# A change to a kernel

A Trainium2 kernel in raw Bass. Each change is traced through the code before it is run; then its result is given, and at the end why.

## The inputs

From the reference program:

~~~python
D_MODEL = 1024
BATCH = 1
SEQ = 256
DEPTH = 1
DEC_BATCH = 8
DEC_SEQ = 4
PAST_LEN = 2048
PAGE_SIZE = 128
D_MIX = D_MODEL
D_RET = D_MIX // 2
D_MOBA = D_MIX - D_RET
RET_HEADS = 4
RET_DK = D_RET // RET_HEADS
RET_DV = D_RET // RET_HEADS
RET_CHUNK = 128
MOBA_HEADS = 8
MOBA_HD = D_MOBA // MOBA_HEADS
MOBA_BLOCK = 256
MOBA_TOPK = 3
MOBA_Q_BLOCK = 64
N_EXPERTS = 32
TOP_K = 4
D_FF = D_MODEL
SWIGLU_LIMIT = 7.0
SWIGLU_ALPHA = 1.702
ROPE_BASE = 10000.0
EPS = 1e-5
D_IN = 4 * D_RET + 3 * D_MOBA
SPLIT_POINTS = (D_RET, 2 * D_RET, 3 * D_RET, 4 * D_RET, 4 * D_RET + D_MOBA, 4 * D_RET + 2 * D_MOBA)
NEG = -1e30
kernel_name = 'hymba_retention_moba_moe_step'
_drawn_inputs = setup_inputs
def setup_inputs(seed: int = 0) -> dict:
    key = jax.random.key(seed)
    ks = jax.random.split(key, 18)
    f32 = jnp.float32
    n_pages = PAST_LEN // PAGE_SIZE
    n_used = DEC_BATCH * n_pages
    n_phys = n_used + n_used // 4
    def nrm(k, shape, s):
        return jax.random.normal(k, shape, f32) * s
    return {
        'x_prompt': nrm(ks[0], (BATCH, SEQ, D_MODEL), 1.0),
        'x_sample': nrm(ks[1], (DEC_BATCH, DEC_SEQ, D_MODEL), 1.0),
        'cache_k': nrm(ks[2], (DEPTH, n_phys, PAGE_SIZE, MOBA_HEADS, MOBA_HD), 1.0),
        'cache_v': nrm(ks[3], (DEPTH, n_phys, PAGE_SIZE, MOBA_HEADS, MOBA_HD), 1.0),
        'state_ret': nrm(ks[4], (DEPTH, DEC_BATCH, RET_HEADS, RET_DK, RET_DV), 0.3),
        'page_table': jax.random.permutation(ks[5], n_phys)[:n_used].reshape(DEC_BATCH, n_pages).astype(jnp.int32),
        'norm1_g': 1.0 + nrm(ks[6], (DEPTH, D_MODEL), 0.02),
        'w_in': nrm(ks[7], (DEPTH, D_MODEL, D_IN), D_MODEL ** -0.5),
        'ret_norm_g': 1.0 + nrm(ks[8], (DEPTH, D_RET), 0.02),
        'w_out': nrm(ks[9], (DEPTH, D_MIX, D_MODEL), D_MIX ** -0.5),
        'norm2_g': 1.0 + nrm(ks[10], (DEPTH, D_MODEL), 0.02),
        'router_w': nrm(ks[11], (DEPTH, D_MODEL, N_EXPERTS), D_MODEL ** -0.5),
        'router_b': nrm(ks[12], (DEPTH, N_EXPERTS), 0.01),
        'w_gate_up': nrm(ks[13], (DEPTH, N_EXPERTS, D_MODEL, 2 * D_FF), D_MODEL ** -0.5),
        'b_gate_up': nrm(ks[14], (DEPTH, N_EXPERTS, 2 * D_FF), 0.01),
        'w_down': nrm(ks[15], (DEPTH, N_EXPERTS, D_FF, D_MODEL), D_FF ** -0.5),
        'b_down': nrm(ks[16], (DEPTH, N_EXPERTS, D_MODEL), 0.01),
        'final_norm_g': 1.0 + nrm(ks[17], (D_MODEL,), 0.02),
    }
def setup_inputs(seed=0):
    import zlib
    import numpy as np
    out = dict(_drawn_inputs(seed))
    spreads = {}
    factors = {'b_gate_up': 8.0, 'b_down': 8.0, 'final_norm_g': 2.853}
    for name, (base, spread) in spreads.items():
        noise = np.random.default_rng([zlib.crc32(name.encode()), seed]).standard_normal(out[name].shape)
        drawn = base * np.exp(spread * noise) if base else spread * noise
        out[name] = __import__('jax').numpy.asarray(drawn.astype(out[name].dtype))
    for name, factor in factors.items():
        out[name] = (out[name] * factor).astype(out[name].dtype)
    return out
~~~

## The kernel

This version passes the check below. Parts that the changes do not touch are left out, as marked.

~~~python
from contextlib import ExitStack
import numpy as np
import concourse.bass as bass
from concourse import mybir
F32 = mybir.dt.float32
I32 = mybir.dt.int32
U32 = mybir.dt.uint32
ALU = mybir.AluOpType
ACT = mybir.ActivationFunctionType
AXX = mybir.AxisListType.X
P = 128
D = 1024
KC = D // P
LP = 256
NS = 32
SEQS = 8
PAGES = 16
TILES = 3
TOK = LP + NS
COLS = (P, P, NS)
E = 32
F2 = 2048
SLOTS = 64
PAIRS = E // 2
ROUNDS = -(-TOK // SLOTS)
EXTRA = 18
RING = 9
WSLOT = 4096
PLACE = (7, 0, 6, 4, 5, 3, 1, 2)
PARTS = 6
TAIL_BANKS = ((3, 4), (6, 7))
LAST_PAIR = (0, 1, 2, 3, 6, 7, 8, 9, 4, 5, 10, 11)
BIG = 1.0e4
NEG = -1.0e30
EPS = 1e-5
RH = 4
MH = 8
SCALE = 64 ** -0.5
KSCALE = 128 ** -0.5
LIMIT = 7.0
ALPHA = 1.702
LOGITS = (4, 6, 4)
HEADS0 = (0, 2, 4, 6, 1, 3, 5, 7)
HEADS1 = (0, 2, 1, 3, 4, 6, 5, 7)
GAMMA = [1.0 - 2.0 ** (-5 - h) for h in range(RH)]
def shape_constants():
    parts = []
    def put(name, a):
        full = np.zeros((P, a.shape[1]), np.float32)
        full[: a.shape[0]] = a
        parts.append((name, full))
# ... lines 52 to 91 left out
    put("before8", np.tile(np.tril(np.ones((8, 8)), -1).reshape(1, 64), (P, 1)))
    put("valid", valid)
    first_late = sum(a.shape[1] for _, a in parts)
    put("iota", np.tile(np.arange(ROUNDS * SLOTS, dtype=np.float32), (P, 1)))
    put("earlier", np.triu(np.ones((P, P)), 1))
    put("ones", np.ones((P, P)))
    put("expert", np.tile(np.eye(E), (P // E, 1)))
# ... lines 99 to 104 left out
    def __init__(self, banks, full, empty):
        self.banks, self.full, self.empty, self.n, self.base = banks, full, empty, 0, 0
    def bank(self):
        return self.banks[self.n % 2]
    def wait_empty(self, pe):
        if self.n >= 2:
            pe.wait_ge(self.empty, self.base + (self.n - 1))
    def filled(self, instruction):
        instruction.then_inc(self.full, 1)
        self.n += 1
        return self.n
    def wait_full(self, eng):
        eng.wait_ge(self.full, self.base + (self.n + 1))
    def emptied(self, instruction):
        instruction.then_inc(self.empty, 1)
        self.n += 1
        return self.n
    def loop(self, base):
        self.base = base
    def leave(self, passes, per_pass):
        self.base = 0
        self.n += (passes - 1) * per_pass
def build_kernel(nc, t, table, outs):
    with ExitStack() as ctx:
        def sem(name):
            return ctx.enter_context(nc.semaphore(name))
        ncols = table["late"][0]
        late_cols = sum(c for _, c in table.values()) - ncols
        WORDS = 53176
        arena = ctx.enter_context(nc.sbuf_tensor("arena", [P, WORDS], F32))
        psum = ctx.enter_context(nc.psum_tensor("psum", [P, 8, 512], F32))
        def at(start, *dims):
            flat = arena[:, start:start + int(np.prod(dims))]
            if len(dims) == 1:
                return flat
            names = "abcd"[:len(dims)]
            return flat.rearrange(f"p ({' '.join(names)}) -> p {' '.join(names)}",
                                  **dict(zip(names, dims)))
        win = at(0, 3, KC, 512)
        state = at(12288, SEQS, RH, P)
        DN = 16384
# ... lines 146 to 155 left out
        KV = DN + 8192
        C0 = KV + 8192
        consts = at(C0, ncols)
        def const(name):
            a, n = table[name]
            return consts[:, a:a + n]
# ... lines 162 to 167 left out
        LT = cur
# ... lines 169 to 174 left out
        def v_raw(n):
            home = KV + 4096 * (n % 3) if n % 3 < 2 else 12288 if n < 6 else 0
            return at(home, 4, 2 * 512)
        k_raw = at(KV, 4, 4 * 512)
        HT = cur; cur += 2304
        h_t = at(HT, KC, TOK)
        Z = cur; cur += 4608
# ... lines 182 to 187 left out
        SR = cur; cur += 4096
        s_raw = at(SR, 2, PAGES * P)
        Q = cur; cur += 3328
# ... lines 191 to 193 left out
        MX = cur; cur += 2304
# ... lines 195 to 202 left out
        PT = cur; cur += 1024
# ... lines 204 to 207 left out
        SLOT_AT = [WSLOT * place for place in PLACE] + [Q]
# ... lines 209 to 243 left out
        def token_sum(tile):
            a, b = TAIL_BANKS[tile]
            return psum[:, a:b + 1, :]
# ... lines 247 to 255 left out
        RW = C0 + table["cos"][0]
# ... lines 257 to 262 left out
        before = at(RW + 154, 2, 64)
# ... lines 264 to 270 left out
        def late_const(name):
            return at(late_at[name], table[name][1])
        iota, earlier = late_const("iota"), late_const("earlier")
# ... lines 274 to 287 left out
        BLOCKS = [4, 5, 6, 0, 1, 2, 3]
        SLOT = [0, 1, 2, 0, 1, 2, 0]
# ... lines 290 to 314 left out
        sig_ready, var_ready, std_ready, ret_ready = map(sem, (
            "sig_ready", "var_ready", "std_ready", "ret_ready"))
        wo_full, y_zero, y_ready, y_std, y_rstd, hn_ready = map(sem, (
            "wo_full", "y_zero", "y_ready", "y_std", "y_rstd", "hn_ready"))
        lg_full, d4_ready, e4_ready, gates_ready, rank_full = map(sem, (
            "lg_full", "d4_ready", "e4_ready", "gates_ready", "rank_full"))
# ... lines 321 to 338 left out
        def wait_all(engine, marks):
            for semaphore, value in marks:
                engine.wait_ge(semaphore, value)
        def extra_pairs(engine):
            engine.wait_ge(over_ready, 1)
            return engine.value_load(n_over_i[0:1, 0:1], min_val=0, max_val=EXTRA)
        K_UNITS = 2 * PAGES
        V_SETS = PAGES
        UNITS_IN = (3, 3, 3, 3, 3, 4, 3, 3, 4, 3, 0, 0, 0, 0)
        assert sum(UNITS_IN) == K_UNITS
        @block.tensor
        def _(pe):
            A = Ring((0, 1), a_full, a_empty)
            V = Ring((2, 3), d_full, d_empty)
            mm, tr = nc.tensor.matmul, nc.tensor.transpose
            def transposes(ring, blocks, rows=P):
                ring.wait_empty(pe)
                b = ring.bank()
                col = 0
                for src in blocks:
                    m = src.shape[1]
                    last = tr(psum[0:m, b, col:col + rows], src, ident[0:rows, 0:rows])
                    col += rows
                return ring.filled(last)
            def evacuated(marks):
                for ring, n in marks:
                    pe.wait_ge(ring.empty, n)
            pe.sem_inc(u_read, 1)
            def stay_awake(bank, times):
                for _ in range(times):
                    mm(psum[:, bank, :].rearrange("p (a b) -> p a b", a=4), ident,
                       ident.unsqueeze(1).broadcast_to([P, 4, P]), start=True, stop=True)
            pe.wait_ge(consts_in, 16)
            stay_awake(5, 2)
            pe.wait_ge(gains_in, 64)
            V.wait_empty(pe)
# ... lines 375 to 378 left out
            for tile in range(2):
                stay_awake(5, 2)
                pe.wait_ge(x_in[tile], 16)
                for ring, k0 in ((A, 0), (V, 4)):
                    n = transposes(ring, [x_sb[:, tile, k * P:(k + 1) * P] for k in range(k0, k0 + 4)])
            stay_awake(5, 2)
            pe.wait_ge(x_scaled, 1)
            n_x = transposes(A, [x_sb[0:NS, 2, k * P:(k + 1) * P] for k in range(KC)], NS)
            pe.wait_ge(a_empty, n_x)
            pe.wait_ge(d_empty, V.n)
            def sample_part(b):
                pe.wait_ge(win_in[b % 3], 16 * (b // 3 + 1))
                w = win[:, b % 3]
                A.wait_empty(pe)
                for k in range(KC):
                    for j in range(4):
                        last = mm(psum[NS * j:NS * (j + 1), A.bank(), 0:P],
                                  h_t[:, k, LP:TOK], w[:, k, j * P:(j + 1) * P],
                                  start=k == 0, stop=k == KC - 1)
                return A.filled(last)
# ... lines 399 to 428 left out
            def slot_transposes(slot):
                return [transposes(A, [z[0:COLS[tile], slot, tile, c * P:(c + 1) * P] for c in range(4)],
                                   COLS[tile]) for tile in range(TILES)]
            q_bank = A.bank()
            stay_awake(5, 2)
            mark["q_sample"] = (a_full, sample_part(0), q_bank)
            prompt_part(0, 0)
# ... lines 436 to 467 left out
            mark["z4"] = [(a_empty, n_rk)]
            def p_transposes(v):
                g, q = v // 4, v % 4
                pe.wait_ge(probs_ready, g + 1)
                n = transposes(A, [s_raw[:, g, 512 * q + 256 * x + r:512 * q + 256 * (x + 1):2]
                                   for x in range(2) for r in range(2)])
                mark[f"pt{v}"] = (a_full, n)
                return n
            def own_transposes(g):
                pe.wait_ge(own_probs, g + 1)
                V.wait_empty(pe)
                tr(psum[0:NS, V.bank(), 0:P], own_s[:, g, :], ident)
                pe.wait_ge(o_recip, g + 1)
                for s in range(4):
                    last = mm(psum[NS * s:NS * (s + 1), V.bank(), P:P + 1], ident[:, s::4], sm[:, g, 50:51],
                              start=True, stop=True)
                return V.filled(last)
            def values(v, n_pt, n_own=None):
                g, q = v // 4, v % 4
                pe.wait_ge(a_empty, n_pt)
                if q == 0:
                    pe.wait_ge(s_evac, 8)
                    pe.wait_ge(d_empty, n_own)
                    pe.wait_ge(mvs_ready, 1)
                    for s in range(4):
                        mm(psum[NS * s:NS * (s + 1), 6 + g, :], pt_own[0:NS, g, s::4],
                           mv_s[0:NS, :], start=True, stop=False, skip_group_check=True)
                for x in range(2):
                    n = 2 * v + x
                    pe.wait_ge(v_in[n % 3], 64 * (n // 3 + 1))
                    for r in range(2):
                        for s in range(4):
                            j = 2 * x + r
                            last = mm(psum[NS * s:NS * (s + 1), 6 + g, :],
                                      pt_sb[:, v % 2, j * P + s:(j + 1) * P:4],
                                      v_raw(n)[:, s, 512 * r:512 * (r + 1)], start=False,
                                      stop=q == 3 and j == 3, skip_group_check=True)
                    last.then_inc(v_used, 1)
            def o_transposes(g):
                pe.wait_ge(o_norm, g + 1)
                n = transposes(V, [o_sb[g][:, c * P:(c + 1) * P] for c in range(4)])
                mark[f"o_t{g}"] = (d_full, n)
# ... lines 510 to 513 left out
            mark["z5"] = [(a_empty, n_rv)]
            pt = p_transposes(0)
            po = own_transposes(0)
            for u in range(6):
# ... lines 518 to 525 left out
                V.filled(last)
            values(0, pt, po)
            prompt_part(6, 0)
            pt = p_transposes(1)
            values(1, pt)
            prompt_part(6, 1)
            n_rg = sample_part(6)
            mark["block6"] = (a_full, A.n)
            mark["z6"] = [(a_empty, n_rg)]
            pt = p_transposes(2)
            values(2, pt)
            pe.wait_ge(p_probs, 1)
            for u in range(6):
# ... lines 539 to 569 left out
            mark["ret_t"] = [(A.full, A.n), (V.full, V.n)]
            pt = p_transposes(3)
            values(3, pt)
            evacuated(rt)
            sc = []
# ... lines 575 to 586 left out
            for tile, ring in ((0, A), (1, V)):
# ... lines 588 to 592 left out
                if tile == 0:
                    n_st1 = n
                    mark["st1"] = (a_empty, n)
            pt = p_transposes(4)
            values(4, pt, po)
            o_transposes(0)
            pt = p_transposes(5)
            def output_part(tile, half, bank, chunks):
                for k in chunks:
                    last = mm(psum[:, bank, :], mix_t[:, k, tile * P:(tile + 1) * P],
                              win[:, (7 + half) % 3, k, :], start=k == 4, stop=k == 3,
                              skip_group_check=True)
                return last
            def output_sample(half):
                A.wait_empty(pe)
                for k in range(KC):
                    for j in range(4):
                        last = mm(psum[NS * j:NS * (j + 1), A.bank(), 0:P], mix_t[:, k, LP:TOK],
                                  win[:, (7 + half) % 3, k, j * P:(j + 1) * P],
                                  start=k == 0, stop=k == KC - 1)
                mark[f"w_out_s{half}"] = (a_empty, A.filled(last))
            def retention_output(tile):
                A.wait_empty(pe)
                for h in range(RH):
                    o = psum[:, A.bank(), h * P:(h + 1) * P]
                    last = mm(o, sc_p[:, tile, h, :], z_rv[:, tile, h * P:(h + 1) * P],
                              start=True, stop=tile == 0, skip_group_check=True)
                    if tile == 1:
                        last = mm(o, qd_t[:, h, :], st1[:, h, :], start=False, stop=True,
                                  skip_group_check=True)
                mark["ret_out"] = (a_empty, A.filled(last))
            def sample_retention_output():
                A.wait_empty(pe)
                o = [psum[NS * h:NS * (h + 1), A.bank(), 0:P] for h in range(RH)]
                for h in range(RH):
                    mm(o[h], sc_s[0:NS, h, :], z_rv[0:NS, 2, h * P:(h + 1) * P],
                       start=True, stop=False, skip_group_check=True)
                for s in range(SEQS):
                    for h in range(RH):
                        last = mm(o[h], qdm_flat[:, h, NS * s:NS * (s + 1)], state[:, s, h, :],
                                  start=False, stop=s == SEQS - 1, skip_group_check=True)
                A.filled(last)
            pe.wait_ge(d_empty, sc[2])
            pe.wait_ge(state_in, 16)
            sample_retention_output()
            values(5, pt)
            def sample_state(h):
                pe.wait_ge(vblk_ready, h + 1)
                for half in range(2):
                    V.wait_empty(pe)
                    last = mm(psum[:, V.bank(), :], k_dec[0:NS, 2, h, :],
                              v_blk[0:NS, 4 * half:4 * half + 4, :], start=True, stop=True)
                    V.filled(last)
                mark[f"vblk{h}"] = (V.full, V.n)
            attention, retention = range(4, 8), range(4)
            pe.wait_ge(s_evac, 8)
            evacuated(prompt_mix)
            pe.wait_ge(win_in[1], 16 * 3)
            sample_state(0)
            pt = p_transposes(6)
            values(6, pt)
            sample_state(1)
            output_part(0, 0, 4, attention)
            pe.wait_ge(a_empty, n_st1)
            retention_output(0)
            retention_output(1)
            pe.wait_ge(own_ready, 1)
            output_part(1, 0, 5, attention)
            sample_state(2)
            pe.wait_ge(o_norm, 1)
            pe.wait_ge(win_in[2], 16 * 3)
            output_part(0, 1, 6, attention)
            sample_state(3)
            pt = p_transposes(7)
            values(7, pt)
            pe.wait_ge(ret_ready, 1)
            ret_mix = []
            for tile, ring in ((0, A), (1, V), (2, A)):
                r = COLS[tile]
                ret_mix.append((ring, transposes(ring, [tmp[0:r, tile, c, :] for c in range(4)], r)))
            mark["ret_mix"] = [(r.full, n) for r, n in ret_mix]
            o_transposes(1)
            def logits(tile):
                w = COLS[tile]
                for k in range(KC):
                    last = mm(psum[0:w, LOGITS[tile], E * tile:E * (tile + 1)], h2_t[:, k, tile * P:tile * P + w],
                              rw[:, k, :], start=k == 0, stop=k == KC - 1)
                return last
            def norm_transposes(tile):
                for ring, k0 in ((A, 0), (V, 4)):
                    transposes(ring, [hn[:, tile, k * P:(k + 1) * P] for k in range(k0, k0 + 4)])
            evacuated(ret_mix[:1])
            output_part(0, 0, 4, retention).then_inc(wo_full, 1)
            output_part(0, 1, 6, retention).then_inc(wo_full, 1)
            pe.wait_ge(a_empty, A.n)
            pe.wait_ge(d_empty, V.n)
            output_sample(0)
            output_sample(1)
            output_part(1, 0, 5, retention).then_inc(wo_full, 1)
            output_part(1, 1, 7, attention)
            output_part(1, 1, 7, retention).then_inc(wo_full, 1)
            mark["w_out"] = (wo_full, 4)
            pe.wait_ge(hn_ready, 1)
            norm_transposes(0)
            n_0 = (A.n, V.n)
            pe.wait_ge(hn_ready, 2)
            n_2 = transposes(A, [hn[0:NS, 2, k * P:(k + 1) * P] for k in range(KC)], NS)
            pe.wait_ge(a_empty, n_0[0])
            pe.wait_ge(d_empty, n_0[1])
            pe.wait_ge(router_in, 32)
            logits(0)
            pe.wait_ge(hn_ready, 3)
            norm_transposes(1)
            pe.wait_ge(a_empty, n_2)
            logits(2).then_inc(lg_full, 1)
            stay_awake(7, 1)
            pe.wait_ge(a_empty, A.n)
            pe.wait_ge(d_empty, V.n)
            logits(1).then_inc(lg_full, 1)
            pe.wait_ge(late_in, 48)
            def count(tile, lhs, src, **flags):
                return mm(psum[:, 5, E * tile:E * (tile + 1)], lhs, picked[:, src, :],
                          skip_group_check=True, **flags)
            pe.wait_ge(picked_ready, 2)
            count(0, earlier, 0, start=True, stop=True)
            count(1, ones, 0, start=False, stop=False)
            count(2, ones, 0, start=False, stop=False)
            count(2, earlier, 2, start=False, stop=False)
            pe.wait_ge(picked_ready, 3)
            count(1, earlier, 1, start=False, stop=True)
            count(2, ones, 1, start=False, stop=True).then_inc(rank_full, 1)
            for tile in range(TILES):
                last = mm(psum[:, 0, 0:E], ones, picked[:, tile, :], start=tile == 0, stop=tile == TILES - 1)
            last.then_inc(rank_full, 1)
            def gather(n, kk):
                pe.wait_ge(sel_ready, n + 1)
                for m in range(2):
                    for bank in range(2):
                        cols = slice(512 * bank + 256 * kk + m, 512 * bank + 256 * (kk + 1), 2)
                        o = psum[:, 6 + bank, P * (2 * kk + m):P * (2 * kk + m + 1)]
                        for tile in range(2):
                            mm(o, hn[:, tile, cols], sel[:, tile].rearrange("p a b -> p (a b)"),
                               start=tile == 0, stop=False, skip_group_check=True)
                    for bank in range(2):
                        cols = slice(512 * bank + 256 * kk + m, 512 * bank + 256 * (kk + 1), 2)
                        o = psum[:, 6 + bank, P * (2 * kk + m):P * (2 * kk + m + 1)]
                        rows = slice(NS * bank, NS * (bank + 1))
                        last = mm(o, hn[rows, 2, cols], sel[rows, 2].rearrange("p a b -> p (a b)"),
                                  start=False, stop=True, skip_group_check=True)
                if kk == 1:
                    last.then_inc(xt_full, 1)
            def combine(m, units):
                for u in units:
                    tile, half = u // 2, u % 2
                    if u >= 2:
                        pe.wait_ge(comb_added, m * 5 + (u - 1))
                    if u < 4:
                        last = mm(psum[:, 3 + half, :], sgt[:, P * tile:P * (tile + 1)],
                                  out2[:, 512 * half:512 * (half + 1)], start=True, stop=True)
                    else:
                        for j in range(4):
                            last = mm(psum[NS * j:NS * (j + 1), 3, 0:256], sgt[:, 2 * P:2 * P + NS],
                                      out2[:, 256 * j:256 * (j + 1)], start=True, stop=True)
                    last.then_inc(comb_full, 1)
            def bias(n, e):
                pe.wait_ge(u_read, n * 2 + (e + 1))
                for b, g in ((0, 0), (1, 1), (0, 1), (1, 0)):
                    mm(psum[64 * g:64 * (g + 1), b, :], esel[E * b:E * (b + 1), e, :],
                       bgu[E * b:E * (b + 1), g, :], start=True, stop=False, skip_group_check=True)
            def turn_a(n, e):
                pe.wait_ge(a_ready, n * 2 + (e + 1))
                for m in range(4):
                    last = tr(psum[:, 5, P * m:P * (m + 1)], a_sb[:, m::4], ident)
                last.then_inc(at_full, 1)
            def place_y(m, halves):
                pe.wait_ge(sgt_ready, m + 1)
                pe.wait_ge(comb_added, m * 5)
                for tile, half in halves:
                    mm(psum[:, TAIL_BANKS[tile][half], :], ident, y[:, tile, 512 * half:512 * (half + 1)],
                       start=True, stop=False, skip_group_check=True)
                mm(psum[:, 0, 0:256], ident, y_quarters, start=True, stop=False, skip_group_check=True)
# ... lines 774 to 778 left out
                def token_tile(tile, half):
                    return mm(psum[:, TAIL_BANKS[tile][half], :], sgt[:, P * tile:P * (tile + 1)],
                              out2[:, 512 * half:512 * (half + 1)], start=False, stop=True,
                              skip_group_check=True)
# ... lines 783 to 843 left out
            def last_pair(n, landed):
# ... lines 845 to 899 left out
                down(1, 1)
            stay_awake(V.bank(), 1)
            pe.wait_ge(hn_copied, 1)
            gather(0, 0)
# ... lines 904 to 907 left out
            last.then_inc(gt_full, 1)
            stay_awake(4, 2)
            pe.wait_ge(bias_in, 48)
            pe.sem_inc(out_ready, 1)
            pe.sem_inc(sgt_full, 1)
            def in_turn(i, half):
                return lambda part: ((12 * half + part) % RING, i * 64 + 16 * ((12 * half + part) // RING + 1))
            def in_extra(n):
                return lambda part: (part % RING, n * 32 + (16 * (part // RING) - 144)) if part % RING < 3 else \
                    (part, n * 16 + 96)
# ... lines 918 to 936 left out
        def _(act):
            A = Ring((0, 1), a_full, a_empty)
            chain = [0]
            def link(ins):
                chain[0] += 1
                ins.then_inc(act_step, 1)
                act.wait_ge(act_step, chain[0])
            def copy(out, in_, scale=1.0):
                return nc.scalar.activation(out, in_, ACT.Copy, scale=scale)
            def evacuate(out, rows=P, width=512):
                A.wait_full(act)
                A.emptied(copy(out, psum[0:rows, A.bank(), 0:width]))
            def evacuate_sample(out):
                A.wait_full(act)
                for j in range(4):
                    ins = copy(out[:, P * j:P * (j + 1)], psum[NS * j:NS * (j + 1), A.bank(), 0:P])
                A.emptied(ins)
            def evacuate_scaled(dst, w, tile, chunks, gains):
                A.wait_full(act)
                for n, k in enumerate(chunks):
                    ins = copy(dst[:, k, tile * P:tile * P + w],
                               psum[:, A.bank(), n * w:(n + 1) * w], scale=gains[:, k:k + 1])
                A.emptied(ins)
            def evacuate_t(dst, tile):
                w = COLS[tile]
                A.wait_full(act)
                A.emptied(copy(dst[:, 0:4, tile * P:tile * P + w],
                               psum[:, A.bank(), 0:4 * w].rearrange("p (c w) -> p c w", c=4)))
            act.wait_ge(zeroed, 1)
            act.wait_ge(consts_in, 16)
            def square(tile):
                r = COLS[tile]
                act.wait_ge(x_in[tile], 16)
                link(nc.scalar.activation(at(MX, D)[0:r], x_sb[0:r, tile, :], ACT.Square,
                                          accum_out=stat[0:r, tile:tile + 1]))
            def square_root(tiles):
                nc.scalar.activation(stat[:, 3 + tiles.start:3 + tiles.stop], stat[:, tiles], ACT.Sqrt,
                                     scale=1.0 / D, bias=const("eps")).then_inc(x_rms, 1)
# ... lines 975 to 987 left out
            def evacuate_block(dst, tile=0):
                A.wait_full(act)
                A.emptied(copy(dst[:, tile, :], psum[:, A.bank(), :], scale=stat[:, 6 + tile:7 + tile]))
            def evacuate_scores(n):
                act.wait_ge(k_scored, 4 * n + 4)
                copy(s_raw[:, n // 4, 512 * (n % 4):512 * (n % 4 + 1)], psum[:, (4, 6)[n % 2], :])\
                    .then_inc(s_evac, 1)
            def probabilities(g):
                act.wait_ge(soft_bias, g + 1)
                for b in range(8):
                    s = s_raw[:, g, 256 * b:256 * (b + 1)]
                    ins = nc.scalar.activation(s, s, ACT.Exp, bias=sm[:, g, 24 + b:25 + b],
                                               scale=SCALE, accum_out=sm[:, g, 40 + b:41 + b])
                ins.then_inc(probs_ready, 1)
                nc.scalar.activation(own_s[:, g, :], own_s[:, g, :], ACT.Exp,
                                     bias=sm[:, g, 32:33], scale=SCALE,
                                     accum_out=sm[:, g, 48:49]).then_inc(own_probs, 1)
            def evacuate_pt(v):
                if v >= 2:
                    act.wait_ge(v_used, 2 * (v - 1))
                evacuate(pt_sb[:, v % 2, :])
# ... lines 1009 to 1036 left out
            act.wait_ge(a_empty, A.n)
            copy(mv_s[0:NS, :], z[0:NS, 2, 2, :]).then_inc(mvs_ready, 1)
            evacuate_block(z[:, 0])
            evacuate_scores(4)
            evacuate_block(z[:, 0], 1)
            evacuate_scores(5)
            evacuate_sample(z[0:NS, 0, 2, :])
            act.wait_ge(mk_stored, 32)
            evacuate_block(z[:, 1])
            evacuate_scores(6)
            evacuate_block(z[:, 1], 1)
            evacuate_scores(7)
            evacuate_sample(z[0:NS, 1, 2, :])
            evacuate_block(z_rv)
            probabilities(0)
            evacuate_block(z_rv, 1)
            evacuate_sample(z_rv[0:NS, 2, :])
            evacuate_pt(0)
            act.wait_ge(p_bias, 1)
            for b in range(MH):
                ins = nc.scalar.activation(s_prompt[:, b, :], s_prompt[:, b, :], ACT.Exp,
                                           bias=pm[:, 16 + b:17 + b], scale=SCALE,
                                           accum_out=pm[:, 32 + b:33 + b])
            for h in range(MH):
                s = s_prompt[:, 8 + 2 * h:10 + 2 * h, :]
                ins = nc.scalar.activation(s, s, ACT.Exp, bias=pm[:, 24 + h:25 + h], scale=SCALE,
                                           accum_out=pm[:, 40 + h:41 + h])
            ins.then_inc(p_exp, 1)
            evacuate_block(z_rg)
            evacuate_pt(1)
            evacuate_block(z_rg, 1)
            evacuate_sample(z_rg[0:NS, 2, :])
            evacuate_pt(2)
            probabilities(1)
            for u in range(0, 6, 2):
                evacuate(pt_prompt[:, 4 * u:4 * u + 4, :].rearrange("p b t -> p (b t)"))
            A.wait_full(act)
            A.emptied(copy(mix_t[:, 4:6, 0:LP], psum[:, A.bank(), :].rearrange("p (c w) -> p c w", c=2)))
            evacuate_t(rq_t, 0)
            evacuate_t(rq_t, 2)
            evacuate_t(rk_t, 0)
            evacuate(qd_t.rearrange("p h t -> p (h t)"))
            evacuate_pt(3)
            evacuate(st1.rearrange("p h t -> p (h t)"))
            evacuate_pt(4)
            evacuate_pt(5)
            act.wait_ge(qdec_ready, 1)
            act.wait_ge(kdec_ready, 1)
            evacuate_sample(ret_o[0:NS, 2].rearrange("p h d -> p (h d)"))
            evacuate_pt(6)
            evacuate(ret_o[:, 0].rearrange("p h d -> p (h d)"))
            evacuate(ret_o[:, 1].rearrange("p h d -> p (h d)"))
            wait_all(act, mark["z6"])
            nc.scalar.activation(sig_g, z_rg.rearrange("p t (h d) -> p t h d", h=RH),
                                 ACT.Sigmoid).then_inc(sig_ready, 1)
            act.wait_ge(var_ready, 1)
            nc.scalar.activation(stat[:, 36:48], stat[:, 24:36], ACT.Sqrt, scale=1.0 / P,
                                 bias=const("eps")).then_inc(std_ready, 1)
            evacuate_pt(7)
            evacuate_scaled(mix_t, P, 0, range(4), gain[:, 16:20])
            evacuate_scaled(mix_t, NS, 2, range(4), gain[:, 16:20])
            def root(n, tile):
                act.wait_ge(y_ready, n + 1)
                link(nc.scalar.activation(hn[:, tile, :], y[:, tile, :], ACT.Square,
                                          accum_out=stat[:, 9 + tile:10 + tile]))
                nc.scalar.activation(stat[:, 12 + tile:13 + tile], stat[:, 9 + tile:10 + tile], ACT.Sqrt,
                                     scale=1.0 / D, bias=const("eps")).then_inc(y_std, 1)
            def scaled(n, tile):
                act.wait_ge(y_rstd, n + 1)
                copy(hn[:, tile, :], y[:, tile, :], scale=stat[:, 15 + tile:16 + tile])\
                    .then_inc(hn_ready, 1)
            root(0, 0)
            evacuate_sample(out_s0[0:NS, :])
            evacuate_sample(out_s1[0:NS, :])
            scaled(0, 0)
            root(1, 2)
            scaled(1, 2)
            act.wait_ge(st2_stored, 16)
            root(2, 1)
            evacuate_scaled(h2_t, P, 0, range(4), gain[:, 8:16])
            evacuate_scaled(h2_t, NS, 2, range(KC), gain[:, 8:16])
            evacuate_scaled(h2_t, P, 1, range(4), gain[:, 8:16])
            act.wait_ge(hn_ready, 2)
            copy(hn[NS:2 * NS, 2, :], hn[0:NS, 2, :]).then_inc(hn_copied, 1)
            act.wait_ge(d4_ready, 1)
            nc.scalar.activation(top_w, top_w, ACT.Exp).then_inc(e4_ready, 1)
            def gathered(n):
                act.wait_ge(xt_full, n + 1)
                for k in range(KC):
                    ins = copy(xt[:, k, :], psum[:, 6 + k // 4, P * (k % 4):P * (k % 4 + 1)],
                               scale=gain[:, 20 + 4 * (k % 2) + k // 2:21 + 4 * (k % 2) + k // 2])
                ins.then_inc(xt_ready, 1)
            def pair(n, ahead):
                for e in range(2):
                    act.wait_ge(glu_ready, n * 2 + (e + 1))
                    nc.scalar.activation(sg_sb, g_sb, ACT.Sigmoid, scale=ALPHA).then_inc(sigm_ready, 1)
                    act.wait_ge(at_full, n * 2 + (e + 1))
                    copy(at_sb.rearrange("p q t -> p (q t)"), psum[:, 5, :]).then_inc(at_ready, 1)
                    if e == 0:
                        act.wait_ge(sgt_full, n + 2)
                        copy(sgt, psum[:, 7, 0:TILES * P]).then_inc(sgt_ready, 1)
                    elif ahead:
                        gathered(n + 1)
                    act.wait_ge(w_used, n * 12 + PARTS * (e + 1))
                    for g in range(2):
                        ins = copy(out2[64 * e:64 * (e + 1), 512 * g:512 * (g + 1)],
                                   psum[64 * g:64 * (g + 1), 2, :])
                    ins.then_inc(out_ready, 1)
            def last_pair(n):
                for e in range(2):
                    act.wait_ge(glu_ready, n * 2 + (e + 1))
# ... lines 1148 to 1170 left out
            def root_last(tile, total):
                nc.scalar.activation(stat[:, 53 + tile:54 + tile], total, ACT.Sqrt,
                                     scale=1.0 / D, bias=const("eps")).then_inc(sq_ready, 1)
# ... lines 1174 to 1184 left out
        def _(dve):
            V = Ring((2, 3), d_full, d_empty)
            v = nc.vector
            chain = [0]
            def link(ins):
                chain[0] += 1
                ins.then_inc(dve_step, 1)
                dve.wait_ge(dve_step, chain[0])
            def evacuate(out, rows=P, width=512):
                V.wait_full(dve)
                V.emptied(v.tensor_copy(out, psum[0:rows, V.bank(), 0:width]))
            def evacuate_sample(out):
                V.wait_full(dve)
                for j in range(4):
                    ins = v.tensor_copy(out[:, P * j:P * (j + 1)], psum[NS * j:NS * (j + 1), V.bank(), 0:P])
                V.emptied(ins)
            def evacuate_scaled(dst, w, tile, chunks, gains):
                V.wait_full(dve)
                for n, k in enumerate(chunks):
                    ins = v.tensor_scalar(dst[:, k, tile * P:tile * P + w],
                                          psum[:, V.bank(), n * w:(n + 1) * w],
                                          gains[:, k:k + 1], None, ALU.mult)
                V.emptied(ins)
            def evacuate_t(dst, tile):
                w = COLS[tile]
                V.wait_full(dve)
                V.emptied(v.tensor_copy(dst[:, 0:4, tile * P:tile * P + w],
                                        psum[:, V.bank(), 0:4 * w].rearrange("p (c w) -> p c w", c=4)))
# ... lines 1213 to 1229 left out
            def k_transposes(first, last):
                for u in range(first, last):
                    dve.wait_ge(k_in[u % 4], 16 * (u // 4 + 1))
                    if u >= 2:
                        dve.wait_ge(k_scored, u - 1)
                    v.transpose(kt_sb[:, u % 2, :].rearrange("p (e b r) -> p r e b", e=16, b=32),
                                k_raw[:, u % 4, :]).then_inc(k_trans, 1)
# ... lines 1237 to 1278 left out
            def normalise(g):
                dve.wait_ge(v_used, 8 * (g + 1))
                v.tensor_scalar(o_sb[g], psum[:, 6 + g, :], sm[:, g, 51:52], None, ALU.mult).then_inc(o_norm, 1)
            def heads_to_mix(g):
                V.wait_full(dve)
                ps = psum[:, V.bank(), :].rearrange("p (c s h i) -> p c s h i", c=4, s=4, h=MH)
                for c in range(4):
                    for u in range(2):
                        dst = mix_t[64 * u:64 * (u + 1), 4 + c, LP + 16 * g:LP + 16 * (g + 1)]
                        ins = v.tensor_copy(dst.rearrange("p (s i) -> p s i", s=4),
                                            ps[64 * u:64 * (u + 1), c, :, 2 * c + u, :])
                V.emptied(ins)
            def own_reciprocal(g):
                dve.wait_ge(own_probs, g + 1)
                w = sm[:, g, :]
                link(v.reduce_sum(w[:, 49:50], w[:, 40:49], axis=AXX))
                v.reciprocal(w[:, 50:51], w[:, 49:50]).then_inc(o_recip, 1)
            def evacuate_own(g):
                w = sm[:, g, :]
                V.wait_full(dve)
                v.tensor_copy(w[:, 51:52], psum[:, V.bank(), P:P + 1])
                V.emptied(v.tensor_copy(pt_own[0:NS, g, :], psum[0:NS, V.bank(), 0:P]))
# ... lines 1301 to 1310 left out
            def rotate(w, waits):
                for semaphore, value in waits:
                    dve.wait_ge(semaphore, value)
                x1, x2 = w[:, :, :, 0:64], w[:, :, :, 64:128]
                v.tensor_tensor(turn_1, x1, sin, ALU.mult)
                link(v.tensor_tensor(turn_2, x2, sin, ALU.mult))
                v.tensor_tensor(x1, x1, cos, ALU.mult)
                link(v.tensor_tensor(x2, x2, cos, ALU.mult))
                v.tensor_tensor(x1, x1, turn_2, ALU.subtract)
                link(v.tensor_tensor(x2, x2, turn_1, ALU.add))
                dve.sem_inc(rot_done, 1)
# ... lines 1322 to 1393 left out
            def new_states(h):
                for half in range(2):
                    V.wait_full(dve)
                    s = state[:, 4 * half:4 * half + 4, h, :]
                    V.emptied(v.scalar_tensor_tensor(
                        s, s, GAMMA[h] ** 4, psum[:, V.bank(), :].rearrange("p (s d) -> p s d", s=4),
                        ALU.mult, ALU.add))
# ... lines 1401 to 1430 left out
            def inverse(n, tile):
                dve.wait_ge(y_std, n + 1)
                v.reciprocal(stat[:, 15 + tile:16 + tile], stat[:, 12 + tile:13 + tile]).then_inc(y_rstd, 1)
# ... lines 1434 to 1451 left out
            dve.wait_ge(y_rstd, 3)
            v.tensor_scalar(hn[:, 1, :], y[:, 1, :], stat[:, 16:17], None, ALU.mult).then_inc(hn_ready, 1)
            evacuate_scaled(h2_t, P, 1, range(4, 8), gain[:, 8:16])
            def one_hot(n, slots, first, gated):
                dst = selg if gated else sel
                wide = [P, TILES, 2, SLOTS]
                r = rankm[:, :, bass.ds(first, 2)].unsqueeze(3).broadcast_to(wide)
                i = slots.unsqueeze(1).unsqueeze(1).broadcast_to(wide)
                if not gated:
                    v.tensor_tensor(dst, i, r, ALU.is_equal).then_inc(sel_ready, 1)
                    return
                v.tensor_tensor(dst, i, r, ALU.is_equal).then_inc(selg_eq, 1)
                dve.wait_ge(selg_eq, n + 1)
                w = gates[:, :, bass.ds(first, 2)].unsqueeze(3).broadcast_to(wide)
                v.tensor_tensor(dst, dst, w, ALU.mult).then_inc(selg_ready, 1)
# ... lines 1467 to 1518 left out
            def choose_bias(first):
                v.tensor_copy(esel[0:2 * E], late_const("expert")[0:2 * E, bass.ds(first, 2)].unsqueeze(2)
                              .broadcast_to([2 * E, 2, SLOTS]))\
                    .then_inc(esel_ready, 1)
# ... lines 1523 to 1543 left out
            def added(n):
                for i in range(5):
                    tile, half = i // 2, i % 2
                    dve.wait_ge(comb_full, n * 5 + (i + 1))
                    if i < 4:
                        dst, got = y[:, tile, 512 * half:512 * (half + 1)], psum[:, 3 + half, :]
                    else:
                        dst, got = y_quarters, psum[:, 3, 0:256]
                    v.tensor_tensor(dst, got, dst, ALU.add).then_inc(comb_added, 1)
            def place_y():
                for tile, half in ((0, 1), (1, 0), (1, 1)):
                    v.tensor_copy(psum[:, TAIL_BANKS[tile][half], :], y[:, tile, 512 * half:512 * (half + 1)])\
                        .then_inc(y_placed, 1)
# ... lines 1557 to 1622 left out
            def final_norm(n, tile, dst, src, gains):
                dve.wait_ge(sq_ready, n + 1)
                r = stat[:, 53 + tile:54 + tile]
                v.reciprocal(r, r).then_inc(f_rstd, 1)
                dve.wait_ge(f_rstd, n + 1)
                v.scalar_tensor_tensor(dst, src, r, gains, ALU.mult, ALU.mult).then_inc(yo_ready, 1)
# ... lines 1629 to 1633 left out
        def _(pool):
            g_ = nc.gpsimd
            chain = [0]
            def link(ins):
                chain[0] += 1
                ins.then_inc(pool_step, 1)
                pool.wait_ge(pool_step, chain[0])
            link(g_.memset(stat, 0.0))
            pool.sem_inc(zeroed, 1)
            link(g_.memset(z[:, :, 2, :], 0.0))
            pool.sem_inc(zeroed, 1)
            g_.memset(qk.rearrange("p a b c -> p (a b c)"), 0.0).then_inc(qk_zero, 1)
            g_.memset(q_own.rearrange("p a b c -> p (a b c)"), 0.0).then_inc(qk_zero, 1)
            pool.wait_ge(k_rows_ready, 1)
            for u in range(K_UNITS):
                if u >= 4:
                    pool.wait_ge(k_trans, u - 3)
                pool.indirect_dma_start(out=k_raw[:, u % 4, :], out_offset=None, in_=ck,
                                        in_offset=bass.IndirectOffsetOnAxis(ap=k_rows[:, u:u + 1], axis=0),
                                        bounds_check=n_phys * 32 - 1).then_inc(k_in[u % 4], 16)
            def v_set(n):
                if n < 2:
                    pool.wait_ge(k_trans, K_UNITS - 2 + 2 * n)
                elif n > 2:
                    pool.wait_ge(v_used, n - 2)
                if n == 8:
                    pool.wait_ge(*mark["block6"])
                for s in range(4):
                    row = v_rows[:, 4 * (n // 8) + s, n % 8:n % 8 + 1]
                    pool.indirect_dma_start(out=v_raw(n)[:, s, :], out_offset=None, in_=cv,
                                            in_offset=bass.IndirectOffsetOnAxis(ap=row, axis=0),
                                            bounds_check=n_phys * 64 - 1).then_inc(v_in[n % 3], 16)
            def v_block(h):
                if h:
                    pool.wait_ge(*mark[f"vblk{h - 1}"])
                g_.tensor_tensor(v_blk[0:NS],
                                 z_rv[0:NS, 2, h * P:(h + 1) * P].unsqueeze(1).broadcast_to([NS, SEQS, P]),
                                 const("seq_mask")[0:NS].unsqueeze(2).broadcast_to([NS, SEQS, P]),
                                 ALU.mult).then_inc(vblk_ready, 1)
            pool.wait_ge(v_rows_ready, 1)
            for n in range(8):
                v_set(n)
            pool.wait_ge(*mark["block6"])
            link(g_.memset(qdm_flat.rearrange("p a b -> p (a b)"), 0.0))
            pool.sem_inc(qdm_zero, 1)
            for n in range(8, 12):
                v_set(n)
            pool.wait_ge(tables_in, 16)
            pool.wait_ge(*mark["pt3"])
            wait_all(pool, mark["z5"])
            pool.wait_ge(*mark["sc"])
            v_block(0)
            v_set(12)
            v_set(13)
            v_block(1)
            v_set(14)
            v_set(15)
            v_block(2)
            v_block(3)
            pool.wait_ge(st2_ready, 1)
            pool.dma_start(outs[4][0, 0].rearrange("h k v -> k h v"), st2).then_inc(st2_stored, 16)
            pool.wait_ge(state_new, 1)
            pool.dma_start(outs[7][0].rearrange("s h k v -> k (s h) v"),
                           state.rearrange("p s h v -> p (s h) v")).then_inc(state_stored, 16)
            pool.wait_ge(*mark["pt7"])
            link(g_.memset(y[:, 2, :], 0.0))
            pool.sem_inc(y_zero, 1)
            wait_all(pool, mark["ret_mix"])
            link(g_.memset(lg.rearrange("p a b -> p (a b)"), 0.0))
            link(g_.memset(out2, 0.0))
            pool.sem_inc(moe_zero, 1)
            pool.wait_ge(*mark["w_out"])
            g_.memset(sgt, 0.0)
            g_.memset(rankm.rearrange("p a b -> p (a b)"), BIG)
            link(g_.memset(gates.rearrange("p a b -> p (a b)"), 0.0))
            pool.sem_inc(moe_zero, 1)
        @block.sync
        def _(sp):
            head = table["lane"][0] + 2
            sp.dma_start(consts[:, 0:head], t["shape_consts"][:, 0:head]).then_inc(consts_in, 16)
            sp.dma_start(x_sb[0:NS, 2, :], x_s).then_inc(x_in[2], 16)
            sp.dma_start(x_sb[:, 0, :], x_p[:, 0, :]).then_inc(x_in[0], 16)
            sp.dma_start(gain_in[0:8, :], t["norm1_g"][0].rearrange("(k p) -> k p", p=P)).then_inc(gains_in, 16)
            sp.dma_start(gain_in[8:16, :], t["norm2_g"][0].rearrange("(k p) -> k p", p=P)).then_inc(gains_in, 16)
            sp.dma_start(gain_in[16:20, :], t["ret_norm_g"][0].rearrange("(k p) -> k p", p=P)).then_inc(gains_in, 16)
            sp.dma_start(gain2_in[0:4, :], t["norm2_g"][0].rearrange("(k c) -> k c", k=4)).then_inc(gains_in, 16)
            sp.dma_start(page_all, t["page_table"].rearrange("s n -> (s n)").partition_broadcast(P)).then_inc(pages_in, 16)
            sp.dma_start(x_sb[:, 1, :], x_p[:, 1, :]).then_inc(x_in[1], 16)
            def load_block(b):
                if b >= 3:
                    sp.wait_ge(*mark[f"block{b - 3}"])
                src = w_in[:, :, 512 * BLOCKS[b]:512 * (BLOCKS[b] + 1)] if b < 7 else \
                    w_out[:, :, 512 * (b - 7):512 * (b - 6)]
                sp.dma_start(win[:, b % 3], src).then_inc(win_in[b % 3], 16)
            def store(prompt, sampled, slot, done):
                sp.dma_start(prompt[0, 0].rearrange("(t p) h d -> p t (h d)", p=P),
                             z[:, slot, 0:2, :]).then_inc(done, 16)
                sp.dma_start(sampled[0].rearrange("s i h d -> (s i) (h d)"),
                             z[0:NS, slot, 2, :]).then_inc(done, 16)
            load_block(0)
            load_block(1)
            sp.dma_start(consts[:, head:], t["shape_consts"][:, head:ncols]).then_inc(tables_in, 16)
            load_block(2)
            load_block(3)
            wait_all(sp, mark["z1"])
            store(outs[2], outs[5], 1, mk_stored)
            load_block(4)
            load_block(5)
# ... lines 1742 to 1749 left out
            def load_part(e, part, slot):
                if part < 4:
                    src = w_gu[e] if isinstance(e, int) else w_gu[bass.ds(e, 1)].rearrange("a d f -> (a d) f")
                    src, dst = src[256 * part:256 * (part + 1), :], gate_slot[slot]
                else:
                    src = w_dn[e] if isinstance(e, int) else w_dn[bass.ds(e, 1)].rearrange("a d f -> (a d) f")
                    src, dst = src[512 * (part - 4):512 * (part - 3), :], down_slot[slot]
                sp.dma_start(dst, src.rearrange("(p m) n -> p m n", p=P)).then_inc(wt_in[slot], 16)
            def load_turn(t):
                load_part(t // PARTS, t % PARTS, t % RING)
# ... lines 1760 to 1799 left out
            TURN, TURNS = 36, 4
# ... lines 1801 to 1839 left out
_INS = ["x_prompt", "x_sample", "cache_k", "cache_v", "state_ret", "page_table", "norm1_g", "w_in",
        "ret_norm_g", "w_out", "norm2_g", "router_w", "router_b", "w_gate_up", "b_gate_up",
        "w_down", "b_down", "final_norm_g"]
_OUTS = [(1, 256, 1024), (8, 4, 1024), (1, 1, 256, 8, 64), (1, 1, 256, 8, 64), (1, 1, 4, 128, 128),
         (1, 8, 4, 8, 64), (1, 8, 4, 8, 64), (1, 8, 4, 128, 128)]
def kernel(**inputs):
# ... lines 1846 to 1850 left out
    tensors = {name: nc.dram_tensor(name, a.shape, mybir.dt.from_np(a.dtype), kind="ExternalInput").ap()
               for name, a in arrays.items()}
    outs = [nc.dram_tensor(f"out_{i}", shape, F32, kind="ExternalOutput").ap()
# ... lines 1854 to 1858 left out
~~~

## The check

Each version is built for the chip and then run in the instruction-level simulator with its race detector on. The run must end, and the outputs must be finite and agree with the reference within bounds. A version can fail by a data race, a semaphore race, a deadlock, NaN or inf, wrong values, a read of memory that it has not written, or a refusal by the build. The simulator fills memory that was never written with NaN and refuses most reads of bytes that still belong to an earlier tile. The race detector takes semaphore waits and drains, with what follows from them, as order. Queue order serves between TensorE's matmuls and transposes, except in the row-tile case below; on another engine it does not order a compute instruction's write after an earlier compute instruction's read, whatever the distance. It also counts as data races, when nothing orders them, two engines on one PSUM bank and 32-partition quadrant, reads included; two matmuls from different row tiles of one tiling mode into one bank and quadrant; and two Pool instructions in which different Q7 cores both read or both write the same 16 partitions, the cores being counted from each operand's start partition. A wait on an engine's compute instruction covers its earlier compute instructions. Most reads of SBUF or PSUM bytes last written under another tensor's name are refused, padding included.

## Change 1, to the kernel above

~~~diff
--- before.py
+++ after.py
@@ -656,6 +656,8 @@
             pe.wait_ge(a_empty, n_st1)
             retention_output(0)
             retention_output(1)
+            pt = p_transposes(7)
+            values(7, pt)
             pe.wait_ge(own_ready, 1)
             output_part(1, 0, 5, attention)
             sample_state(2)
@@ -663,8 +665,6 @@
             pe.wait_ge(win_in[2], 16 * 3)
             output_part(0, 1, 6, attention)
             sample_state(3)
-            pt = p_transposes(7)
-            values(7, pt)
             pe.wait_ge(ret_ready, 1)
             ret_mix = []
             for tile, ring in ((0, A), (1, V), (2, A)):
@@ -697,18 +697,19 @@
             n_0 = (A.n, V.n)
             pe.wait_ge(hn_ready, 2)
             n_2 = transposes(A, [hn[0:NS, 2, k * P:(k + 1) * P] for k in range(KC)], NS)
+            stay_awake(4, 2)
+            pe.wait_ge(hn_ready, 3)
+            norm_transposes(1)
             pe.wait_ge(a_empty, n_0[0])
             pe.wait_ge(d_empty, n_0[1])
             pe.wait_ge(router_in, 32)
             logits(0)
-            pe.wait_ge(hn_ready, 3)
-            norm_transposes(1)
             pe.wait_ge(a_empty, n_2)
             logits(2).then_inc(lg_full, 1)
-            stay_awake(7, 1)
             pe.wait_ge(a_empty, A.n)
             pe.wait_ge(d_empty, V.n)
             logits(1).then_inc(lg_full, 1)
+            stay_awake(7, 1)
             pe.wait_ge(late_in, 48)
             def count(tile, lhs, src, **flags):
                 return mm(psum[:, 5, E * tile:E * (tile + 1)], lhs, picked[:, src, :],
@@ -718,6 +719,7 @@
             count(1, ones, 0, start=False, stop=False)
             count(2, ones, 0, start=False, stop=False)
             count(2, earlier, 2, start=False, stop=False)
+            stay_awake(7, 1)
             pe.wait_ge(picked_ready, 3)
             count(1, earlier, 1, start=False, stop=True)
             count(2, ones, 1, start=False, stop=True).then_inc(rank_full, 1)
@@ -1086,13 +1088,13 @@
             evacuate_pt(6)
             evacuate(ret_o[:, 0].rearrange("p h d -> p (h d)"))
             evacuate(ret_o[:, 1].rearrange("p h d -> p (h d)"))
+            evacuate_pt(7)
             wait_all(act, mark["z6"])
             nc.scalar.activation(sig_g, z_rg.rearrange("p t (h d) -> p t h d", h=RH),
                                  ACT.Sigmoid).then_inc(sig_ready, 1)
             act.wait_ge(var_ready, 1)
             nc.scalar.activation(stat[:, 36:48], stat[:, 24:36], ACT.Sqrt, scale=1.0 / P,
                                  bias=const("eps")).then_inc(std_ready, 1)
-            evacuate_pt(7)
             evacuate_scaled(mix_t, P, 0, range(4), gain[:, 16:20])
             evacuate_scaled(mix_t, NS, 2, range(4), gain[:, 16:20])
             def root(n, tile):
@@ -1685,8 +1687,8 @@
             v_block(0)
             v_set(12)
             v_set(13)
+            v_set(14)
             v_block(1)
-            v_set(14)
             v_set(15)
             v_block(2)
             v_block(3)
~~~

### Trace

1. Hunks in order.
 - PE: `p_transposes(7)`/`values(7)` move from after `sample_state(3)` to after `retention_output(1)`. They touch ring A, `pt_sb[:,1]`, `s_raw[:,1]`, bank 7, `v_in`, `v_used`.
 - PE: a new `stay_awake(4, 2)`; `norm_transposes(1)` moves ahead of `logits(0)` (rings A, V, bank 4); `stay_awake(7, 1)` moves behind `logits(1)`.
 - PE: a second `stay_awake(7, 1)` inside the rank counts.
 - ACT: `evacuate_pt(7)` moves ahead of the sigmoid.
 - Pool: `v_set(14)` moves ahead of `v_block(1)`.

2. Do the two ends of ring A still pair up? PE fills A with p6, ret(0), ret(1), p7, then the `ret_mix` tiles. Between ret(1) and the old p7 place stood only `output_part` (no ring) and `sample_state` (ring V), so p7 keeps its A number. ACT empties pt(6), ret_o 0, ret_o 1, pt(7), then `evacuate_scaled`: the same order. The value in `mark["pt7"]` is unchanged, and ring V's order is untouched.

3. Does `evacuate_pt(7)` overwrite live data? It waits `v_used >= 2*(7-1)` = 12, reached when `values(5)` has finished n=11, the last reader of slot 1. `values(6)` reads slot 0. The sigmoid formerly ran before this write and pt was consumed afterwards; `sig_g` and `pt_sb` must therefore be live in either order only if disjoint. Their addresses are partly left out. However, `sig_g` is read later for the gating that leads to `ret_ready`, after the old write too, so an overlap would already have destroyed it.

4. Can `values(7)` starve? It needs sets 14 (`v_in[2]` 320) and 15 (`v_in[0]` 384). Pool: set 14 waits `v_used` 12, from `values(5)`, which precedes `sample_state(0)` on PE. `v_block(1)` waits `mark["vblk0"]`, filled by `sample_state(0)`. Set 15 waits 13, met midway through `values(6)`. PE now reaches `values(7)` after `sample_state(1)`, which already needed `v_block(1)`. No edge points backward: `v_block(2)` and `v_block(3)` serve only later states.

5. Does early set 14 clobber its buffer? `v_raw(14)` is home 0, shared with n=8 and n=11. Value 12 is the increment after n=11, and block 6's reads were waited for at n=8. `w_out` sits in `win` slots 1 and 2. That closes it.

6. Bank 7 in `values(7)`: `v`=7 gives `6 + g` = 7, with `start=False`, continuing the group opened in `values(4)`. The intervening matmuls use banks 4, 5, 6 or rings. `output_part(1, 1, 7, ...)` still follows `o_transposes(1)`, which waits `o_norm` 2, hence `normalise(1)`.

7. Does an earlier pt7 or `v_used` 16 cover too little? Both used to cover `sample_state(3)`. Pool waits `state_new` before `mark["pt7"]`; by its name and the stored tensor it follows `new_states`, which waits V full for state 3, though its increment is left out. The SP weight-load waits and the placement of `o_sb` are also left out, so some uncertainty stays here.

8. Is `stay_awake(4, 2)` on a bank still being read? Bank 4 held tile 0 half 0 of the output. `hn_ready` 2 includes `scaled(0, 0)`, reached through `y_rstd`, `y_std` and `y_ready`, after y tile 0 was formed; the DVE add itself is left out. `logits(0)` formerly wrote that bank under the same `hn_ready` wait. Its later `start=k == 0` overwrites the identity product; the Trainium skill states that such a start clears the bits over the bank. Then `logits(2)` uses columns 64 to 95, after tile 0 has finished its accumulation.

9. Does the earlier `hn_ready` 3 wait deadlock? `logits(0)` carries no increment, so no engine waits on it separately. Tile 1 needs `root(2, 1)`, whose inputs come from `wo_full` and `st2_stored`, already ahead. `norm_transposes(1)` on A needs norm0's A bank emptied: ACT does so after `root(2, 1)`. On V it needs only older fills. `logits(0)` still waits `n_0`, `logits(2)` waits `n_2`, and `logits(1)` waits all of A and V.

10. Bank 7 fillers: y tile 1 was read from banks 5 and 7 before `hn_ready` 3, which precedes both fillers. DVE then reads logits in 4 and 6. The second filler splits the count group in bank 5 without touching its bits; `gather` opens bank 7 later on the same PE queue. All use full 128-row tiles.

11. Nothing printed breaks. The riskiest new access is `stay_awake(4, 2)`, closed by `pe.wait_ge(hn_ready, 2)`; the remaining doubt is the left-out waits of step 7. The forecast is a pass.

Verdict before the run: it passes the check (chance of passing: 82 in 100).

### Result

The version passed the check. It also gave the right result on a Trainium2 chip.

## Why change 1 passed

A near version failed with a data race:

~~~text
PsumBankConflict: PSUM bank conflict (core 0): DVE READ(psum) and the earlier PE WRITE(psum) both use PSUM bank 7, partitions 0-31, and nothing orders them: the earlier instruction is PE instruction #1401 and engine DVE is only synchronized with PE instructions through #1383.
Prior Instruction I-1691 :  PE Matmult out=[dt.float32@psum_set+3584:[[4096, 128], [1, 512]]] in=[dt.float32@arena_set+32768:[[53176, 128], [0, 4], [1, 128]], dt.float32@arena_set+32768:[[53176, 128], [1, 128]]] start_tensor_calc=True stop_tensor_calc=True tile_size=(128, 128) tile_position=(0, 0) 
[cut]
~~~

From that version to this one:

~~~diff
--- before.py
+++ after.py
@@ -698,5 +698,5 @@
             pe.wait_ge(hn_ready, 2)
             n_2 = transposes(A, [hn[0:NS, 2, k * P:(k + 1) * P] for k in range(KC)], NS)
-            stay_awake(7, 2)
+            stay_awake(4, 2)
             pe.wait_ge(hn_ready, 3)
             norm_transposes(1)
~~~

The easiest place to break was the new filler ahead of `pe.wait_ge(hn_ready, 3)`. At that point PE has waited only for `hn_ready` 2.

`stay_awake(4, 2)` writes bank 4, which held tile 0, half 0 from `output_part(0, 0, 4, retention)`. `pe.wait_ge(hn_ready, 1)` already orders that bank's reader: `scaled(0, 0)` follows `root(0, 0)` and its `y_ready`. The DVE sums themselves are left out.

The near version differs only in `stay_awake(7, 2)`. Bank 7 then still held tile 1, half 1 from `output_part(1, 1, 7, retention)`. Its reader is ordered before PE only at `hn_ready` 3, through `y_ready`, `y_std` and `y_rstd` of tile 1.

The message fits. Its PE output offset 3584 is 7 × 512, and both operands sit at arena 32768, as when `ident` is both operands. PE #1401 is 18 past #1383. The 16 transposes of `norm_transposes(0)` and `n_2`, then two fillers, make 18, so #1383 is likely the last `wo_full` matmul and #1401 the second filler. The DVE reader is likely the tile 1 sum.

The deciding rule is in the message and in the Trainium skill's PSUM page: two engines on one bank and quadrant need an order. Both `stay_awake(7, 1)` calls here come after `hn_ready` 3.

The trace in hindsight. Steps 8 and 10 decided it: bank 4 is free under the earlier `hn_ready` waits, while both bank 7 fillers stand behind `hn_ready` 3. The near version's message bears out that bank 7 was not free there; the pass, not the message, bears out that bank 4 was. Step 10's closing "All use full 128-row tiles" is too wide if it takes in `gather`, whose sample matmuls read 32 rows, `hn[rows, 2, cols]`; it holds for the fillers and the counts.

The recounts hold: `v_used` 12 for set 14 and 13 for set 15, `v_in[2]` 320 and `v_in[0]` 384, home 0 for sets 8, 11 and 14.

Step 3's argument about `sig_g` and `pt_sb` rested on addresses that are left out, and no printed wait puts the read of `sig_g` "after the old write too"; step 7 rested on left-out waits and a semaphore's name. The pass settles both doubts for the simulator's check. Step 8 also leaned on DVE adds that are left out.

To carry over. When a filler matmul is added or moved ahead of a wait, check which result its PSUM bank last held and whether an earlier wait already covers that result's reader. Here bank 4 was free before `hn_ready` 3 and bank 7 was not.
